# A change to a kernel

A Trainium2 kernel in Tile. Each change is traced through the code before it is run; then its result is given, and at the end why.

## The inputs

From the reference program:

~~~python
D_MODEL = 1024
BATCH = 1
SEQ = 1024
DEPTH = 1
GRID_W = 64
CTX_LEN = 256
N_HEADS = 8
HEAD_DIM = 64
ATTN_W = N_HEADS * HEAD_DIM
WIN_ROWS_MAX = 8
WIN_COLS = 16
FOURIER_GROUPS = 4
FOURIER_GROUP_DIM = 64
FOURIER_W = FOURIER_GROUPS * FOURIER_GROUP_DIM
CONV_W = 256
CONV_K = 31
N_BRANCHES = 3
NORM_EPS = 1e-6
IN_SIZES = (ATTN_W,) * 4 + (FOURIER_W,) * 2 + (CONV_W,) * 3 + (D_MODEL,) * N_BRANCHES
IN_W = sum(IN_SIZES)
kernel_name = 'hybrid_natten_fourier_conformer_prefix_block'
_drawn_inputs = setup_inputs
def setup_inputs(seed: int = 0) -> dict:
    key = jax.random.key(seed)
    ks = jax.random.split(key, 20)
    def nrm(k, shape, s):
        return jax.random.normal(k, shape, jnp.float32) * s
    return {
        'x': nrm(ks[0], (BATCH, SEQ, D_MODEL), 1.0),
        'c': nrm(ks[1], (BATCH, D_MODEL), 1.0),
        'ctx': nrm(ks[2], (BATCH, CTX_LEN, D_MODEL), 1.0),
        'c_ctx': nrm(ks[3], (D_MODEL,), 1.0),
        'w_mod': nrm(ks[4], (DEPTH, D_MODEL, 3 * D_MODEL), 0.5 * D_MODEL ** -0.5),
        'b_mod': nrm(ks[5], (DEPTH, 3 * D_MODEL), 0.01),
        'g_pre': 1.0 + nrm(ks[6], (DEPTH, D_MODEL), 0.02),
        'g_post': 1.0 + nrm(ks[7], (DEPTH, D_MODEL), 0.02),
        'w_in': nrm(ks[8], (DEPTH, D_MODEL, IN_W), D_MODEL ** -0.5),
        'rpb': nrm(ks[9], (DEPTH, N_HEADS, 2 * WIN_ROWS_MAX - 1, 2 * WIN_COLS - 1), 0.5),
        'w_four': nrm(ks[10], (DEPTH, FOURIER_W, FOURIER_W), FOURIER_W ** -0.5),
        'conv_dw': nrm(ks[11], (DEPTH, CONV_K, CONV_W), CONV_K ** -0.5),
        'conv_db': nrm(ks[12], (DEPTH, CONV_W), 0.01),
        'conv_ln_g': 1.0 + nrm(ks[13], (DEPTH, CONV_W), 0.02),
        'conv_ln_b': nrm(ks[14], (DEPTH, CONV_W), 0.01),
        'w_pw': nrm(ks[15], (DEPTH, CONV_W, CONV_W), CONV_W ** -0.5),
        'p_attn': nrm(ks[16], (DEPTH, ATTN_W, D_MODEL), ATTN_W ** -0.5),
        'p_four': nrm(ks[17], (DEPTH, FOURIER_W, D_MODEL), FOURIER_W ** -0.5),
        'p_conv': nrm(ks[18], (DEPTH, CONV_W, D_MODEL), CONV_W ** -0.5),
        'w_out': nrm(ks[19], (DEPTH, D_MODEL, D_MODEL), D_MODEL ** -0.5),
    }
def setup_inputs(seed=0):
    import zlib
    import numpy as np
    out = dict(_drawn_inputs(seed))
    spreads = {}
    factors = {'b_mod': 5.172,
     'g_pre': 6.523,
     'g_post': 25.982,
     'rpb': 5.323,
     'conv_db': 50.985,
     'conv_ln_g': 39.654,
     'conv_ln_b': 64.0}
    for name, (base, spread) in spreads.items():
        noise = np.random.default_rng([zlib.crc32(name.encode()), seed]).standard_normal(out[name].shape)
        drawn = base * np.exp(spread * noise) if base else spread * noise
        out[name] = jnp.asarray(drawn.astype(out[name].dtype))
    for name, factor in factors.items():
        out[name] = (out[name] * factor).astype(out[name].dtype)
    return out
~~~

## The kernel

This version passes the check below. Parts that the changes do not touch are left out, as marked.

~~~python
import math
from contextlib import ExitStack
import numpy as np
import concourse.bass as bass
import concourse.tile as tile
from concourse import mybir
from concourse._compat import with_exitstack
from concourse.masks import make_identity
F32 = mybir.dt.float32
F32R = mybir.dt.float32r
BF16 = mybir.dt.bfloat16
AF = mybir.ActivationFunctionType
ALU = mybir.AluOpType
PSUM = bass.MemoryType.PSUM
DRAM = bass.MemoryType.DRAM
P = 128
D = 1024
T = 1024
TC = 256
KT = D // P
EPS = 1e-6
NEG = -1.0e30
GW = 64
ROWS = T // GW
CONV_K = 31
PADL = CONV_K // 2
RPB_R0 = 5
RPB_ROWS = 26
RPB_PITCH = 32
Q0, K0, V0, GA0, UF0, GF0, CA0, CB0, GC0, SA0, SF0, SC0 = (
    0, 512, 1024, 1536, 2048, 2304, 2560, 2816, 3072, 3328, 4352, 5376,
)
COL_BSH, COL_BSC, COL_GPRE, COL_C, COL_DB, COL_LG, COL_LB, COL_DW = 0, 8, 16, 24, 32, 34, 36, 38
NCOL = COL_DW + 2 * CONV_K
def dap(ap, offset, dims):
    return bass.AP(tensor=ap.tensor, offset=ap.offset + offset, ap=dims)
def f32(ap):
    return ap.bitcast(F32)
@with_exitstack
def block_kernel(ctx: ExitStack, tc: tile.TileContext, x, ctxt, cvec, cctx, wmodt, wgate,
                 rows2, cols, w_in, rpbp, w_four, w_pw, pst, w_out, masks, bdc, bds, dcos, dsin, out):
    nc = tc.nc
    pe, act, dve, pool, sp = nc.tensor, nc.scalar, nc.vector, nc.gpsimd, nc.sync
    def after(later, earlier):
        tc.add_manual_dep(later.ins, earlier.ins.name,
                          mybir.DependencyInfo(mybir.DependencyClass.NoSync, mybir.DependencyReason.DATA),
                          reason="issue order")
    def pools(stack, **kw):
        return stack.enter_context(tc.tile_pool(reuse_waits="tile", **kw))
    dpool = ctx.enter_context(tc.tile_pool(name="dpool", bufs=1, space=DRAM))
    vd = dpool.tile([T + TC, D], F32, name="vd")
    fcd = dpool.tile([8, P, T], F32, name="fcd")
    thd = dpool.tile([16, P, T], F32, name="thd")
    rsd = dpool.tile([1, T], F32, name="rsd")
    wsd = dpool.tile([8, P, 1024], F32, name="wsd")
    cst = ctx.enter_context(tc.tile_pool(name="cst", bufs=1))
    wp = ctx.enter_context(tc.tile_pool(name="wp", bufs=2))
    hstack = ctx.enter_context(ExitStack())
    hp = pools(hstack, name="hp", bufs=1)
    colt = cst.tile([P, NCOL], F32, name="colt")
    sp.dma_start(colt, cols)
    ident = cst.tile([P, P], F32, name="ident")
    make_identity(nc, ident)
    mhalf = cst.tile([P, 1], F32, name="mhalf")
    pool.memset(mhalf, -0.5)
    ones = cst.tile([P, P], F32, name="ones")
    pool.memset(ones, 1.0)
    hb = cst.tile([P, 4], F32, name="hb")
# ... lines 69 to 75 stand in the diff
    held = []
    state = {"raw": 0, "spl": 0}
    def wreq(ap, k, n, parts=1, lo=None):
        wq.append([ap, k, n, None, None, None, parts, lo])
        return len(wq) - 1
    def emit_raw(i):
        while state["raw"] <= min(i, len(wq) - 1):
            e = wq[state["raw"]]
            t = wp.tile([P, e[1], e[2]], F32, tag="raw", bufs=2, name=f"raw{state['raw']}")
            sp.dma_start(t, e[0])
            e[3] = t
            state["raw"] += 1
    def emit_split(i):
        while state["spl"] <= min(i, len(wq) - 1):
            j = state["spl"]
            emit_raw(j)
            e = wq[j]
# ... lines 93 to 103 stand in the diff
                for op, prev in zip(ops, held):
                    after(op, prev)
            state["spl"] += 1
    def wget(i):
        emit_split(i)
        emit_raw(i + 1)
        emit_split(i + 1)
        emit_raw(i + 2)
        return wq[i][4], wq[i][5]
    def wcol(c0, parts=1):
        return wreq(w_in[:, c0:c0 + P].rearrange("(k p) c -> p k c", p=P), KT, P, parts)
    def mm3(ps, wh, wl, mh, ml, start, stop, **kw):
        pe.matmul(ps, wh, mh, start=start, stop=False, **kw)
        pe.matmul(ps, wh, ml, start=False, stop=False, **kw)
        pe.matmul(ps, wl, mh, start=False, stop=stop, **kw)
    def tokens_half(pm, wh, wl, half):
        ps = pm.tile([P, 512], F32, tag="m", name="ps")
        s = slice(half * 512, half * 512 + 512)
        for k in range(KT):
            mm3(ps, wh[:, k], wl[:, k], hh[k][:, s], hl[k][:, s], k == 0, k == KT - 1)
            if k % 2 == 1 and k < KT - 1:
                yield None
        yield ps
    def run(gen):
        ps = None
        for v in gen:
            if v is not None:
                ps = v
        return ps
    def wv(ch, kk):
        return wreq(w_in[kk * 512:(kk + 1) * 512, V0 + ch * 256:V0 + ch * 256 + 256]
                    .rearrange("(k p) c -> p k c", p=P), 4, 256, 2)
    def wdft(m, ch):
        return wreq(m[:, ch * 256:(ch + 1) * 256].rearrange("(k p) c -> p k c", p=P), 4, 256, 2)
    i_s = [[0, 0, 0] for _ in range(8)]
    i_v, i_kc, i_dft = [[0, 0], [0, 0]], [0] * 4, [[0, 0], [0, 0]]
    i_uf = [wcol(UF0 + c * P, 4) for c in range(2)]
    i_cb1 = wcol(CB0 + P)
    for n in range(2):
        for i in range(2):
            i_v[n][i] = wv(n, i)
            i_kc[2 * n + i] = wcol(K0 + (2 * n + i) * P)
    for n in range(4):
        i_dft[n // 2][n % 2] = wdft((dcos, dsin)[n % 2], n // 2)
        if n < 3:
            i_s[n][1] = wcol(SF0 + n * P, 2)
    i_k, i_q, i_ga = [0] * 4, [0] * 4, [0] * 4
    i_k[0], i_q[0] = wcol(K0), wcol(Q0)
    i_s[3][1] = wcol(SF0 + 3 * P)
    i_k[1] = wcol(K0 + P)
    i_p = [0] * 8
    plan = [["s0", "s1", "q1", "s2"], ["k2", "g0", "q2", "s3"], ["k3", "g1", "q3", "s4"],
            ["g2", "s5", "g3", "s6"]]
    for what in sum(plan, []) + ["s7"]:
        n = int(what[1])
        if what[0] == "k":
            i_k[n] = wcol(K0 + n * P)
        elif what[0] == "q":
            i_q[n] = wcol(Q0 + n * P)
        elif what[0] == "g":
            i_ga[n] = wcol(GA0 + n * P)
        else:
            i_s[n][2] = wcol(SC0 + n * P)
    i_f = [wcol(SF0 + d * P) for d in (4, 5)]
    pairs = []
# ... lines 169 to 188 stand in the diff
    pz = pools(stm, name="pz", bufs=2)
    pst0 = pools(st, name="pst0", bufs=2, space=PSUM)
    ps0 = pools(st, name="ps0", bufs=1, space=PSUM)
    sman = ExitStack()
    sman.enter_context(tc.manual_schedule(engines={
        mybir.EngineType.PE, mybir.EngineType.Activation, mybir.EngineType.DVE, mybir.EngineType.Pool,
        mybir.EngineType.SP}))
    H = (slice(0, 512), slice(512, 1024))
    def wide(tag, name):
        return wp.tile([P, KT, P], F32, tag=tag, name=name).rearrange("p k c -> p (k c)")
    def row_load(src, tag):
        r = wide("wlo", f"sr_{tag}")[0:1]
        sp.dma_start(r, src)
        return r, p0.tile([P, D], F32, name=f"sb_{tag}")
    def row_act(b, h, ps):
        act.activation(b[:, H[h]], ps, AF.Tanh, scale=0.5)
    def row_end(b, h, ps):
        dve.scalar_tensor_tensor(out=b[:, H[h]], in0=b[:, H[h]], scalar=1.0, in1=ps, op0=ALU.add, op1=ALU.mult)
    def row_half(r, b, h):
        ps = pst0.tile([P, 512], F32, tag="tp", name="ps")
        pe.matmul(ps, ones[0:1, :], r[:, H[h]], start=True, stop=True)
        row_act(b, h, ps)
        row_end(b, h, ps)
    wts = {}
    def load_mod(kt):
        wts[kt] = []
        for s in range(2):
            if kt < 5:
                t = pz.tile([P, D], F32, tag="wmod", name="wt", bufs=NB)
            else:
                t = p0.tile([P, D], F32, tag=f"x{2 * (kt - 5) + s}", name="wt")
            sp.dma_start(t, wmodt[s * D + kt * P:s * D + (kt + 1) * P, :])
            wts[kt].append(t)
    def modulation(kt, row, av, sv, which=(0, 1)):
        m = pz.tile([P, 1], F32, tag="mm", name="m")
        for s in which:
            jk = pz.tile([P, D], F32, tag="junk", name="jk", bufs=1)
            dve.tensor_tensor_reduce(out=jk, in0=wts[kt][s], in1=row, scale=0.5,
                                     scalar=colt[:, 8 * s + kt:8 * s + kt + 1],
                                     op0=ALU.mult, op1=ALU.add, accum_out=m if s else sv[:, kt:kt + 1])
        if 1 in which:
            dve.scalar_tensor_tensor(out=av[:, kt:kt + 1], in0=m, scalar=1.0,
                                     in1=colt[:, COL_GPRE + kt:COL_GPRE + kt + 1], op0=ALU.add, op1=ALU.mult)
    def norm_load(src, i, pl):
        xt = pl.tile([P, D], F32, tag=f"x{i}", name=f"x{i}")
        sp.dma_start(xt, src[i * P:(i + 1) * P, :])
        return xt
    def norm_scale(xt, pl, jp, jtag, eng=None):
        jk = jp.tile([P, D], F32, tag=jtag, name="sq", bufs=1)
        ms = pl.tile([P, 1], F32, tag="ms", name="ms", bufs=3)
        if eng is dve:
            dve.tensor_tensor_reduce(out=jk, in0=xt, in1=xt, scale=1.0 / D, scalar=EPS, op0=ALU.mult,
                                     op1=ALU.add, accum_out=ms)
        else:
            ss = pl.tile([P, 1], F32, tag="ss", name="ss", bufs=3)
            act.activation(jk, xt, AF.Square, accum_out=ss)
            dve.tensor_scalar(out=ms, in0=ss, scalar1=1.0 / D, scalar2=EPS, op0=ALU.mult, op1=ALU.add)
        rs = pl.tile([P, 1], F32, tag="rs", name="rs", bufs=3)
        pool.tensor_tensor(out=rs, in0=ms, in1=mhalf, op=ALU.pow)
        return lambda: dve.tensor_scalar(out=xt, in0=xt, scalar1=rs, scalar2=None, op0=ALU.mult)
    av = cst.tile([P, KT], F32, name="av")
# ... lines 250 to 254 left out
    c_ps = [[ps0.tile([P, 512], F32, name=f"c{c}_{h}") for h in range(2)] for c in range(3)]
    def w0_load(k):
        w0[k] = [pz.tile([P, 384], F32, tag="w0r", name="wr", bufs=3)]
        sp.dma_start(w0[k][0], w_in[k * P:(k + 1) * P, CA0:CA0 + 384])
    def w0_split(k):
        w0[k] += [pz.tile([P, 384], F32R, tag=f"w0{x}", name=f"w0{x}", bufs=3) for x in "hl"]
        split(*w0[k])
    xT = {}
    def turn(k, h):
# ... lines 264 to 266 left out
        if h == 0:
            if k < 6:
                xT[k] = wide(("raw", "whi", "wlo")[k // 2], f"xT{k}")
# ... lines 270 to 273 left out
        act.copy(xT[k][:, H[h]], tp)
    h32s = {}
    def h_mod(k, h, eng):
        t = h32s[k, h] = pz.tile([P, 512], F32, tag="h32", name="h32", bufs=3)
        src = xT[k][:, H[h]]
# ... lines 279 to 283 left out
    def h_split(k, h, eng=None):
        split(h32s.pop((k, h)), hh[k][:, H[h]], hl[k][:, H[h]], eng)
# ... lines 286 to 288 left out
    def c_part(k, h):
        _, wh, wl = w0[k]
        for lo in range(2):
            for c in range(3):
                cs = slice(c * P, (c + 1) * P)
                if lo:
                    pe.matmul(c_ps[c][h], wh[:, cs], hl[k][:, H[h]], start=False, stop=k == KT - 1)
                else:
                    pe.matmul(c_ps[c][h], wh[:, cs], hh[k][:, H[h]], start=k == 0, stop=False)
                    pe.matmul(c_ps[c][h], wl[:, cs], hh[k][:, H[h]], start=False, stop=False)
# ... lines 299 to 313 left out
    for h in range(2):
        pe.matmul(c_ps[1 + h][1], ones[0:1, :], xrow[0][:, H[h]], start=True, stop=True)
# ... lines 316 to 377 left out
    for k in range(2, KT):
# ... lines 379 to 384 left out
        if k == 4:
            emit_raw(1)
        if k == KT - 1:
            emit_split(0)
# ... lines 389 to 403 left out
    u = [cv.tile([P, T + CONV_K - 1], F32, name=f"u{c}") for c in range(2)]
    cacc = [cva.tile([P, T], F32, name=f"cacc{c}") for c in range(2)]
    for c in range(2):
        pool.memset(u[c][:, 0:PADL], 0.0)
        pool.memset(u[c][:, PADL + T:], 0.0)
# ... lines 409 to 415 left out
    def conv_gen(c):
        for k in range(CONV_K):
            w = dwt[:, c * CONV_K + k:c * CONV_K + k + 1]
            if k == 0:
                dve.tensor_scalar(out=cacc[c], in0=u[c][:, 0:T], scalar1=w,
                                  scalar2=colt[:, COL_DB + c:COL_DB + c + 1], op0=ALU.mult, op1=ALU.add)
            else:
                tc.keep_in_program_order(dve.scalar_tensor_tensor(
                    out=cacc[c], in0=u[c][:, k:k + T], scalar=w, in1=cacc[c], op0=ALU.mult, op1=ALU.add))
# ... lines 425 to 435 left out
    def taps(n):
        for _ in range(n):
# ... lines 438 to 447 left out
    yf = [hcp.tile([P, T], F32, name=f"yf{m}") for m in range(2)]
    fa = pools(bx, name="fa", bufs=1)
    uts = [fa.tile([P, T], F32, tag=f"fold{c}", name=f"ut{c}") for c in range(2)]
# ... lines 451 to 455 left out
    def defer(n, f):
        if now[0] is None:
            f()
        else:
            later.append((now[0] + n, f))
# ... lines 461 to 467 left out
    def gate_tile(wi, pmx, tmp, pre, post):
        wh, wl = wget(wi)
        for h in range(2):
            for ps in tokens_half(pmx, wh, wl, h):
# ... lines 472 to 481 left out
    def col_tile(wi, use):
        wh, wl = wget(wi)
        for h in range(2):
            for v in tokens_half(pm, wh, wl, h):
# ... lines 486 to 488 left out
    def value_part(ch, wi, tiles):
        wh, wl = wget(i_v[ch][wi])
        for t in range(10):
            for kk in range(4):
# ... lines 493 to 497 left out
                mm3(tiles[t // 2][:, t % 2], lh, ll, wh[:, kk], wl[:, kk], k == 0 and t % 2 == 0,
                    k == KT - 1, skip_group_check=True)
            yield
            if wi == 1 and t % 2 == 1:
                for i in range(2):
# ... lines 503 to 506 left out
                    sp.dma_start(vd[(t - 1 + i) * P:(t + i) * P, ch * 512:(ch + 1) * 512],
                                 f32(vs.rearrange("p a b c -> p (a b c)")))
    def context_keys(p):
        wh, wl = wget(i_kc[p])
        ps = pm.tile([P, 256], F32, tag="m", name="ps")
        for k in range(KT):
            mm3(ps, wh[:, k], wl[:, k], ch_[k], cl_[k], k == 0, k == KT - 1)
# ... lines 514 to 517 left out
    def dft_part(ch, i, eo):
        wh, wl = wget(i_dft[ch][i])
        eo.append(pm.tile([P, 2, 256], F32, tag="m", name="eo"))
        for m in range(2):
            ms = slice(m * P, (m + 1) * P)
            for k in range(4):
                mm3(eo[i][:, m], ae[i][0][:, k, ms], ae[i][1][:, k, ms], wh[:, k], wl[:, k], k == 0, k == 3)
# ... lines 525 to 527 left out
        for m in range(2):
# ... lines 529 to 534 left out
            if ch == 0:
                dve.tensor_tensor(out=yf[m][:, T - 1:T - 256:-1], in0=es[:, 1:], in1=pso[:, 1:], op=ALU.add)
            else:
                dve.tensor_tensor(out=yf[m][:, T - 256:T - 512:-1], in0=es, in1=pso, op=ALU.add)
                pool.tensor_copy(yf[m][:, 512:513], edge[m][:, 1:2])
    def put_th(row):
        def use(h, v):
            th = gt.tile([P, 512], F32, tag="gth", name="th")
            act.activation(th, v, AF.Tanh, scale=0.5)
            sp.dma_start(thd[row][:, h * 512:h * 512 + 512], th)
        return use
    hb2 = {}
    def main_b():
# ... lines 548 to 550 left out
        for ch in range(2):
            tiles = [pm.tile([P, 2, 256], F32, tag="m", name="ps") for _ in range(5)]
# ... lines 553 to 561 left out
        for m in range(2):
            sp.dma_start(fcd[4 + m], yf[m])
    main = main_b()
    tap = {"rate": 0.0, "acc": 0.0}
    def adv(n):
        for _ in range(n):
# ... lines 568 to 579 left out
    for k in range(KT):
# ... lines 581 to 586 left out
        split(h32, ch_[k], cl_[k])
# ... lines 588 to 593 left out
    def half_load(src, shape, tag, bp, b2, rtag=None):
        r = b2.tile(shape, F32, tag=rtag or f"cr{tag}", name=f"r_{tag}", bufs=2 if rtag else 1)
        sp.dma_start(r, src)
        hi = bp.tile(shape, F32R, name=f"h_{tag}")
        lo = bp.tile(shape, F32R, name=f"l_{tag}")
        split(r, hi, lo)
        return hi, lo
# ... lines 601 to 603 left out
    ef, of, alt = [], [], []
    def fold(c):
# ... lines 606 to 608 left out
        rev = ut[:, T - 1:512:-1]
# ... lines 610 to 615 left out
        split(e32, eh, el)
        split(o32, oh, ol)
        ef.append((eh, el))
        of.append((oh, ol))
    def fold_alt(c):
# ... lines 621 to 624 left out
        dve.tensor_tensor(out=df, in0=ut[:, 0:T:2], in1=ut[:, 1:T:2], op=ALU.subtract)
        dve.tensor_reduce(out=a32[:, 1:2], in_=df, axis=mybir.AxisListType.X, op=ALU.add)
        ah, al = bp.tile([P, 2], F32R, name=f"ah{c}"), bp.tile([P, 2], F32R, name=f"al{c}")
        split(a32, ah, al)
        alt.append((ah, al))
# ... lines 630 to 634 left out
    for si, (bh_, bl_) in enumerate(((bch, bcl), (bsh, bsl))):
        for k in range(2):
# ... lines 637 to 639 left out
            lo = fa.tile([P, 256], F32R, name=f"wcl{si}{k}")
            split(ps, hi, lo, dve)
            wch[si][k] = (hi, lo)
            adv(2)
    ae = []
    for si, (f, nm) in enumerate(((ef, "a"), (of, "b"))):
        fh = fa.tile([P, 4, 256], F32R, tag="fold0" if si else "foldbh", name=f"{nm}h")
        fl = fa.tile([P, 4, 256], F32R, tag="fold1" if si else "foldbl", name=f"{nm}l")
        for n in range(4):
# ... lines 649 to 652 left out
            split(ps, fh[:, n], fl[:, n], dve)
# ... lines 654 to 656 left out
        ae.append((fh, fl))
    edge = []
    for m in range(2):
# ... lines 660 to 666 left out
        edge.append(ed)
        adv(2)
    for _ in main:
# ... lines 670 to 691 left out
    def bias_base(p, a, h_, ty):
        t = a1.tile([P, 12, 32], F32, tag=f"braw{h_}{ty}", name="braw")
        off = (2 * p + h_) * RPB_ROWS * RPB_PITCH + (RPB_R0 - 4 * a) * RPB_PITCH - 8 * ty
        sp.dma_start(t.rearrange("p a b -> p (a b)"),
# ... lines 696 to 701 left out
    def k_tile(p):
        kst = a1.tile([P, 2, T], F32R, tag="kst", name="kst", bufs=2)
        wh, wl = wget(i_k[p])
        for h in range(2):
            for v in tokens_half(pm, wh, wl, h):
# ... lines 707 to 710 left out
    def q_tile(p):
        wh, wl = wget(i_q[p])
        for h in range(2):
            qd = a1.tile([P, 2, 2, 4, P], F32R, tag="qd", name="qd", bufs=3)
            for v in tokens_half(pm, wh, wl, h):
# ... lines 716 to 731 left out
            kv[p][1].append(qd)
        vc = a1.tile([P, 2, 256], F32R, tag="vc", name="vc", bufs=2)
        sp.dma_start(f32(vc), vd[T:T + TC, p * 256:(p + 1) * 256].rearrange("(b p) e -> p b e", p=P))
# ... lines 735 to 752 left out
    yc = [bp.tile([P, T], F32, name=f"yc{m}") for m in range(2)]
    vs8 = bp.tile([P, 8], F32, name="vs8")
    halves = [slice(h * 512, h * 512 + 512) for h in range(2)]
    def split_ln(src):
        hi = b2.tile([P, 512], F32R, tag="lnh", name="hi", bufs=4)
        lo = b2.tile([P, 512], F32R, tag="lnl", name="lo", bufs=4)
        split(src, hi, lo)
        return hi, lo
    cs = [[split_ln(cacc[c][:, s]) for c in range(2)] for s in halves]
    sqs = [[], []]
    for h, s in enumerate(halves):
# ... lines 764 to 768 left out
        for c in range(2):
# ... lines 770 to 772 left out
            sqs[h].append(split_ln(t))
# ... lines 774 to 784 left out
    sp.dma_start(rsd.rearrange("o (t p) -> p (o t)", p=P), rs8)
    rsb = bp.tile([P, T], F32, name="rsb")
    sp.dma_start(rsb, dap(rsd[0:1, 0:1], 0, [[0, P], [1, T]]))
    adv(7)
    zz = []
    for h, s in enumerate(halves):
        zz.append([])
        for c in range(2):
# ... lines 793 to 799 left out
            zz[h].append(split_ln(z))
    for h, s in enumerate(halves):
        adv(4)
        for m in range(2):
# ... lines 804 to 808 left out
            if h == 1:
                sp.dma_start(fcd[6 + m], yc[m])
    for _ in main:
# ... lines 812 to 816 left out
    attn = [aop.tile([P, T], F32, tag="attn", name="attn0", bufs=2)]
    a2 = pools(ats, name="a2", bufs=2)
    def s_tile(d):
        wh, wl = wget(i_s[d][2])
        for h in range(2):
            for v in tokens_half(pm, wh, wl, h):
                if v is not None:
                    th = a2.tile([P, 512], F32, tag="gth", name="th")
                    act.activation(th, v, AF.Tanh, scale=0.5)
                    sp.dma_start(thd[d][:, h * 512:h * 512 + 512], th)
                yield
    th3 = []
    def ga_tile(p):
        if p == 3:
            wh, wl = wget(i_ga[p])
            for h in range(2):
                for ps in tokens_half(pm, wh, wl, h):
# ... lines 834 to 839 left out
                th3.append(th)
# ... lines 841 to 843 left out
        sp.dma_start(fcd[p], attn[p])
    FILL = {"k": k_tile, "q": q_tile, "s": s_tile, "g": ga_tile}
    live = {}
# ... lines 847 to 854 left out
    def scores(p, a, j, h_):
# ... lines 856 to 858 left out
        r0 = 4 * a
        if h_ == 0:
            vt = a2.tile([P, 3, 256], F32R, tag="vt", name="vt", bufs=2)
            for g in range(3):
                sp.dma_start(f32(vt[0:4 * W, g]),
                             dap(vd[0:1, 0:1], ((r0 + 4 * g) * GW + C) * D + p * 256,
# ... lines 865 to 869 left out
        mov = kst[:, h_].rearrange("p (r c) -> p r c", c=GW)[:, r0:r0 + 12, C:C + W]
# ... lines 871 to 901 left out
    def turn(p, a, j, h_):
        n, kw = 12 * WJ[j], 4 * WJ[j]
        pr, _ = live.pop(("pr", p, a, j, h_))
# ... lines 905 to 917 left out
    def weighted(p, a, j, h_):
        vc = kv[p][2]
        kw = 4 * WJ[j]
        vt, (pt, _) = live["vt", p, a, j], live.pop(("pt", p, a, j, h_))
# ... lines 922 to 954 left out
    for i in range(NU + 4):
        n = i % 16
        if n == 0:
            for _ in cur:
                pass
            if i < NU:
                cur, left = fill_pair(i // 16), 8 * len(plan[i // 16])
                if i > 0:
                    attn.append(aop.tile([P, T], F32, tag="attn", name=f"attn{i // 16}", bufs=2))
# ... lines 964 to 982 left out
        for _ in range(share):
# ... lines 984 to 989 left out
    sp.dma_start(fcd[3], attn[3])
# ... lines 991 to 997 left out
    mgt = [mp.tile([P, 4, T], F32, name=f"mg{i}") for i in range(2)]
    mg = [mgt[d // 4][:, d % 4] for d in range(8)]
    ds = ExitStack()
    gp = pools(ds, name="gp", bufs=1)
    pm = pools(ds, name="pmd", bufs=8, space=PSUM)
    d2s = ExitStack()
    d2 = pools(d2s, name="d2", bufs=5)
    def tmp(name):
        return d2.tile([P, 512], F32, tag="tmp", name=name)
    def slot(i, name):
        return gp.tile([P, T], F32R, tag=f"g{i}", name=name)
    tsum = {n: [slot(4 * i + j, f"t{n}{j}") for j in range(4)] for i, n in enumerate((2, 3, 4))}
    bop = {(1, 1): [(hh[k][:, H[0]], hl[k][:, H[0]]) for k in range(4)],
           (2, 1): [(hh[4 + k][:, H[0]], hl[4 + k][:, H[0]]) for k in range(4)],
           (2, 2): [(hh[4 + k][:, H[1]], hl[4 + k][:, H[1]]) for k in range(4)],
           1: [(hh[k][:, H[1]], hl[k][:, H[1]]) for k in range(4)]}
    for n in (2, 3, 4):
        bop[n] = [(tsum[n][k // 2][:, H[k % 2]], tsum[n][2 + k // 2][:, H[k % 2]]) for k in range(4)]
    MG = (6, 5, 4, 7, 3, 2, 1, 0)
    ts = {}
    def parts(k):
        return [[f32(v) for v in bop[i][k]] for i in ((1, 1), 1, (2, 1), (2, 2))]
    def h_sums(k):
        (b11, l11), (b12, l12), _, (b22, l22) = parts(k)
        for n in (1, 2, 3, 0):
            i = 4 * k + (n - 1) % 4
            ts[n, k] = mg[MG[i // 2]][:, H[i % 2]]
        t0, t1, t2, t3 = (ts[n, k] for n in range(4))
        dve.tensor_tensor(out=t0, in0=b12, in1=l12, op=ALU.add)
        pool.tensor_tensor(out=t2, in0=b22, in1=l22, op=ALU.add)
        dve.tensor_tensor(out=t1, in0=t0, in1=b11, op=ALU.subtract)
        dve.tensor_tensor(out=t1, in0=t1, in1=l11, op=ALU.subtract)
        pool.tensor_tensor(out=t3, in0=t2, in1=t0, op=ALU.subtract)
        dve.tensor_tensor(out=t2, in0=t2, in1=t1, op=ALU.subtract)
    def h_last(k):
        b21, l21 = parts(k)[2]
        t2 = ts[4, k] = ts[2, k]
        pool.tensor_tensor(out=t2, in0=b21, in1=t2, op=ALU.subtract)
        pool.tensor_tensor(out=t2, in0=t2, in1=l21, op=ALU.add)
    def h_split(n, *ks):
        for k in ks:
            split(ts[n, k], *bop[n][k], pool if n == 4 else dve)
    ops = {}
    NP = len(pairs)
    def wtile(nm):
        return [wp.tile([P, KT, P], F32R, tag=t, name=nm) for t in ("whi", "wlo")]
    def put(n, name, src, hl_, j):
        dst = [v[:, 4 * j:4 * j + 4] for v in hl_]
        split(src, *dst, dve)
        ops[n, name] = dst
    def blocks(n):
        if n >= NP:
            c0, c1 = ((n - NP + 4 * i) * P for i in range(2))
            return (mgt[0][:, :, c0:c0 + P], mgt[1][:, :, c0:c0 + P],
                    mgt[0][:, :, c1:c1 + P], mgt[1][:, :, c1:c1 + P])
        r0, r1 = (wq[i][3] for i in pairs[n][2])
        return r0[:, 0:4], r0[:, 4:8], r1[:, 0:4], r1[:, 4:8]
    def prep_a(n):
        if n < NP:
            emit_raw(pairs[n][2][1])
        a11, a12, _, _ = blocks(n)
        c0 = wtile(f"c0{n}")
        put(n, "a11", a11, c0, 0)
        put(n, "a12", a12, c0, 1)
    def wsum(n, i):
        a11, a12, a21, a22 = blocks(n)
        i0, i1, op = ((a21, a22, ALU.add), (ops.get((n, 0)), a11, ALU.subtract), (a11, a21, ALU.subtract),
# ... lines 1065 to 1071 stand in the diff
        put(n, "s1", ops[n, 0], c1, 0)
        put(n, "s2", ops[n, 1], c1, 1)
    def prep_c(n):
        c2 = wtile(f"c2{n}")
        put(n, "s3", ops[n, 2], c2, 0)
        put(n, "s4", ops[n, 3], c2, 1)
    def prep_d(n):
        c3 = (slot(14, f"c3{n}") if n < NP else hp.tile([P, T], F32R, tag="hh7", name=f"c3{n}"))
        c3 = c3.rearrange("p (k c) -> p k c", k=8)
        c3 = c3[:, 0:4], c3[:, 4:8]
        put(n, "a22", blocks(n)[3], c3, 0)
        if n < NP:
            emit_raw(pairs[n][2][1] + 2)
    def product(ps, n, a, b, start):
        ah, al = ops[n, a]
        for k in range(4):
            mm3(ps, ah[:, k], al[:, k], *(bop if n < NP else wop)[b][k], start and k == 0, k == 3, skip_group_check=True)
    def bank(name):
        return pm.tile([P, 512], F32, tag="m", name=name)
    def snap(n, ps, eng, name):
        t = tmp(name) if n < NP else d3.tile([P, 512], F32, name=name, **(dict(tag="tmp", bufs=2) if name == "s5" else dict(tag="c")))
        if eng is act:
            act.copy(t, ps)
        else:
            dve.tensor_copy(t, ps)
        return t
    def emit_th(row, h, src):
        th = d2.tile([P, 512], F32, tag="th", name="th", bufs=2)
        act.activation(th, src, AF.Tanh, scale=0.5)
        sp.dma_start(row[:, H[h]], th)
    def emit_gate(n, i, h, src):
        if n >= NP:
            emit_out(n, i, h, src)
            return
        kind, d, _ = pairs[n]
        s = H[h]
        if kind == "a":
            act.activation(mg[d + i][:, s], src, AF.Tanh, scale=0.5)
        elif kind == "s":
            emit_th(thd[d + i], h, src)
        else:
            th = d2.tile([P, 512], F32, tag="th", name="th", bufs=2)
            act.activation(th, src, AF.Tanh, scale=0.5)
            dve.scalar_tensor_tensor(out=th, in0=th, scalar=1.0, in1=src, op0=ALU.add, op1=ALU.mult)
            pool.tensor_tensor(out=mg[d + i][:, s], in0=mg[d + i][:, s], in1=th, op=ALU.mult)
            sp.dma_start(fcd[d + i][:, s], mg[d + i][:, s])
    def add(n, eng, a, b, name):
        t = tmp(name) if n < NP else a
        eng.tensor_tensor(out=t, in0=a, in1=b, op=ALU.add)
        return t
    px = {}
    def step(n, what):
        if what == "p1":
            px[n, "x"] = bank("x")
            product(px[n, "x"], n, "a11", (1, 1), True)
            px[n, "s1"] = snap(n, px[n, "x"], act, "s1")
        elif what == "p2":
            y = bank("y")
            product(y, n, "a12", (2, 1), True)
            emit_gate(n, 0, 0, add(n, dve, px[n, "s1"], y, "c11"))
        elif what == "p5":
            px[n, "z"] = bank("z")
# ... lines 1134 to 1155 left out
    state["lo"] = dve
    wf = [wget(w) for w in i_f]
    del state["lo"]
# ... lines 1159 to 1182 left out
    prep_c(0)
# ... lines 1184 to 1188 left out
    def stack_load():
        for k in range(8):
            for t, s in zip((hh, hl), H):
                sp.dma_start(f32(t[k][:, H[0]]), fcd[k][:, s])
    def stack_in(*ks):
        for k in ks:
            gh.append(slot(order[2 * k], f"gh{k}"))
            gl.append(slot(order[2 * k + 1], f"gl{k}"))
        for t, s in zip((hh, hl), H):
            for k in ks:
                split(f32(t[k][:, H[0]]), gh[k][:, s], gl[k][:, s], dve)
    def go(n, *what):
        for w in what:
            step(n, w)
    prep_d(0)
    go(0, "p1")
    h_split(3, 2, 3)
    go(0, "p2", "p5")
    h_split(4, 0, 1)
    go(0, "p6")
# ... lines 1209 to 1212 left out
    for r in range(4, 8):
        sp.dma_start(mg[r], fcd[r])
    go(0, "p3")
    go(1, "p1")
    prep_b(1)
    wsum(1, 2)
    wsum(1, 3)
    go(0, "p7", "g7")
    go(1, "p2")
    prep_c(1)
    go(0, "p4")
    prep_d(1)
    for n in range(1, NP):
        more = n + 1 < NP
        if n > 1:
            go(n, "p1", "p2")
        if not more:
            stack_load()
        go(n, "p6")
        if more:
            prep_a(n + 1)
            wsum(n + 1, 0)
            wsum(n + 1, 1)
        else:
            stack_in(0, 1)
            state["lo"] = dve
            emit_split(i_p[0])
        go(n, "p5")
        go(n, "p7")
        if more:
            go(n, "g7")
            prep_b(n + 1)
            wsum(n + 1, 2)
            wsum(n + 1, 3)
        else:
            stack_in(2, 3)
            go(n, "g7")
        go(n, "p3")
        if more:
            prep_c(n + 1)
        else:
            stack_in(4)
        go(n, "p4")
        if more:
            prep_d(n + 1)
    stack_in(5, 6, 7)
    hslot = [f"h{c}{k}" for k in range(KT) for c in "hl"]
    def hw(i, name):
        return hp.tile([P, T], F32, tag=hslot[i], name=name)
    wr = {}
    def load_blocks():
        for b in range(4):
            for j in range(2):
                wr[b, j] = hw(2 * b + j, f"wr{b}{j}")
                r0 = (b // 2) * 512 + j * 256
                sp.dma_start(wr[b, j].rearrange("p (k c) -> p k c", k=2),
                             w_out[r0:r0 + 256, (b % 2) * 512:(b % 2) * 512 + 512].rearrange("(k p) c -> p k c", p=P))
    def wt(n, j, eng):
        i0, i1 = ((1, 0), (3, 4), (3, 1), (2, 5))[n]
        wr[4 + n, j] = hw(8 + 2 * n + j if n < 2 else (2 + j if n == 2 else 12 + j), f"wt{n}{j}") \
            if n != 2 else wr[1, j]
        eng.tensor_tensor(out=wr[4 + n, j], in0=wr[i0, j], in1=wr[i1, j], op=ALU.subtract)
# ... lines 1275 to 1291 stand in the diff
    gate = {}
    gws, grow = {}, []
    def gw_load(k):
        if k < 8:
            t = gws[k] = hw((12, 13, 15)[k % 3], "gw")
            sp.dma_start(t, wgate[k * P:(k + 1) * P, :])
    def gate_rows(k):
        if k == 0:
            act.activation(cth, colt[:, COL_C:COL_C + KT], AF.Tanh, scale=0.5)
            dve.scalar_tensor_tensor(out=csil, in0=cth, scalar=1.0, in1=colt[:, COL_C:COL_C + KT],
                                     op0=ALU.add, op1=ALU.mult)
            dve.tensor_scalar(out=gacc, in0=gws[0], scalar1=csil[:, 0:1], scalar2=None, op0=ALU.mult)
        else:
            dve.scalar_tensor_tensor(out=gacc, in0=gws[k], scalar=csil[:, k:k + 1], in1=gacc,
                                     op0=ALU.mult, op1=ALU.add)
            gw_load(k + 2)
    def grow_load():
        for i in range(2):
            grow.append(hw(12 + i, "grow"))
            sp.dma_start(grow[i], dap(rows2, i * D, [[0, P], [1, D]]))
    def gate_end():
        ggb = gate["ggb"] = hw(15, "ggb")
        for s in H:
            ps = bank("ps")
            pe.matmul(ps, ones, gacc[:, s], start=True, stop=True)
            dve.scalar_tensor_tensor(out=ggb[:, s], in0=ps, scalar=0.5, in1=grow[0][:, s], op0=ALU.mult, op1=ALU.add)
            pool.tensor_tensor(out=ggb[:, s], in0=ggb[:, s], in1=grow[1][:, s], op=ALU.mult)
    thq = {}
    def th_load(d):
        for h in range(2):
            for b in (1, 2):
                t = thq[d, b, h] = tmp("th") if b == 1 else swp.tile([P, 512], F32, tag="sw", name="th")
                sp.dma_start(t, thd[d + 8 * (b == 1)][:, H[h]])
    def project(d):
        wh, wl = wget(i_p[d])
        for h in range(2):
            s = H[h]
            thq[d, 0, h] = mg[d][:, s]
            for b, (k0, k1) in enumerate(((0, 4), (4, 6), (6, 8))):
                ps = bank("ps")
                for k in range(k0, k1):
                    mm3(ps, wh[:, k], wl[:, k], gh[k][:, s], gl[k][:, s], k == k0, k == k1 - 1)
                t = thq[d, b, h]
                dve.scalar_tensor_tensor(out=t, in0=t, scalar=1.0, in1=ps, op0=ALU.add, op1=ALU.mult)
                if b > 0:
                    eng = dve if d == 7 and h == 1 else pool
                    eng.tensor_tensor(out=mg[d][:, s], in0=mg[d][:, s], in1=t, op=ALU.add)
            side(d, h)
    def side(d, h):
        if h == 0 and d < 7:
            th_load(d + 1)
        if (d, h) in GR:
            for k in GR[d, h]:
                gate_rows(k)
        if d == 1:
            wt(0, h, dve)
        elif d == 2:
            wt(1, h, dve)
            wt(2, h, pool)
            if h == 0:
                wstore(0)
        elif d == 3:
            wt(3, h, dve)
            if h == 0:
                wstore(1)
                wstore(2)
        elif d == 4 and h == 0:
            wstore(3)
        elif d == 5 and h == 0:
# ... lines 1361 to 1378 stand in the diff
        gw_load(k)
# ... lines 1380 to 1385 stand in the diff
    yrow = {}
    xts = {}
    def x_load(n):
        for i in range(2):
            t = xts[n, i] = wp.tile([P, D], F32, tag="raw", name="xt", bufs=2)
            r = (n - NP + 4 * i) * P
            sp.dma_start(t, x[r:r + P, :])
    def emit_out(n, i, h, src):
        t = n - NP + 4 * i
        ggb = gate["ggb"]
        sq = d3.tile([P, 512], F32, tag="tmp", name="sq", bufs=2)
        act.activation(sq, src, AF.Square, accum_out=ssum[:, 2 * t + h:2 * t + h + 1])
        if (i, h) == (1, 0):
            y = d3.tile([P, 512], F32, tag="c", name="y")
            dve.tensor_tensor(out=y, in0=src, in1=ggb[:, H[h]], op=ALU.mult)
        else:
            y = src
            pool.tensor_tensor(out=y, in0=y, in1=ggb[:, H[h]], op=ALU.mult)
        yrow[t, h] = y
        if (t, 1 - h) not in yrow:
            return
        v = d3.tile([P, 1], F32, tag="v", name="v", bufs=2)
        dve.tensor_tensor(out=v, in0=ssum[:, 2 * t:2 * t + 1], in1=ssum[:, 2 * t + 1:2 * t + 2], op=ALU.add)
        dve.tensor_scalar(out=v, in0=v, scalar1=1.0 / D, scalar2=16.0 * EPS, op0=ALU.mult, op1=ALU.add)
        rs = d3.tile([P, 1], F32, tag="rs", name="rs", bufs=2)
        pool.tensor_tensor(out=rs, in0=v, in1=mhalf, op=ALU.pow)
        xt = xts[n, i]
        for hh_ in (1 - h, h):
            s = H[hh_]
            dve.scalar_tensor_tensor(out=xt[:, s], in0=yrow[t, hh_], scalar=rs, in1=xt[:, s], op0=ALU.mult, op1=ALU.add)
            sp.dma_start(out[t * P:(t + 1) * P, s], xt[:, s])
    n = NP
    a12 = mgt[1][:, :, 0:P]
    dst = [v[:, 4:8] for v in ops["c0"]]
    for ks in (slice(0, 3), slice(3, 4)):
        split(a12[:, ks], *(v[:, ks] for v in dst), dve)
    ops[n, "a12"] = dst
# ... lines 1423 to 1444 stand in the diff
    wsum(n + 1, 0)
    wsum(n + 1, 1)
    go(n, "p3")
    prep_b(n + 1)
    wsum(n + 1, 2)
    wsum(n + 1, 3)
    prep_c(n + 1)
    go(n, "p4")
    prep_d(n + 1)
    for n in range(NP + 1, NP + 4):
        more = n + 1 < NP + 4
        x_load(n)
        go(n, "p1", "p2")
        go(n, "p6")
        if more:
            prep_a(n + 1)
            wsum(n + 1, 0)
            wsum(n + 1, 1)
        go(n, "p5")
        go(n, "p7")
        go(n, "g7")
        if more:
            prep_b(n + 1)
            wsum(n + 1, 2)
            wsum(n + 1, 3)
        go(n, "p3")
        if more:
            prep_c(n + 1)
        go(n, "p4")
        if more:
            prep_d(n + 1)
    allman.close()
    ds.close()
    ms_.close()
    hstack.close()
def _masks():
    m = np.full((P, 6, 384), NEG, np.float32)
    for a in range(2):
        for jt, (j, W, C) in enumerate(((0, 24, 0), (1, 32, 8), (3, 24, 40))):
            v = m[:, a * 3 + jt, :12 * W].reshape(8, 16, 12, W)
            for r in range(8):
                rs = min(max(8 * a + r - 4, 0), ROWS - 8) - 4 * a
                for c in range(16):
                    cs = min(max(16 * j + c - 8, 0), GW - 16) - C
                    v[7 - r, 15 - c, rs:rs + 8, cs:cs + 16] = 0.0
    return m
def _constants():
    n = np.arange(512)
    ph = 2.0 * np.pi * ((n[:, None] * n[None, :]) % 1024) / 1024.0
    d = np.arange(64)
    pd = 2.0 * np.pi * ((d[:, None] * d[None, :]) % 64) / 64.0
    bc, bs = np.zeros((P, P)), np.zeros((P, P))
    for i in range(2):
        s = slice(64 * i, 64 * i + 64)
        bc[s, s], bs[s, s] = np.cos(pd) / 256.0, np.sin(pd) / 256.0
    return [a.astype(np.float32) for a in (bc, bs, np.cos(ph), np.sin(ph))]
def kernel(**inputs):
    import concourse.bacc as bacc
    from concourse.bass_utils import run_bass_kernel_spmd
    g = {k: np.asarray(v) for k, v in inputs.items()}
    def col(v, n):
        return v.reshape(n, P).T
# ... lines 1507 to 1511 left out
    arrays = {
        "x": g["x"][0], "ctx": g["ctx"][0], "c": g["c"], "c_ctx": g["c_ctx"][None],
        "wmodt": wm[:, :2 * D].T, "wgate": wm[:, 2 * D:],
        "rows2": np.stack([bm[2 * D:], g["g_post"][0]])[None],
        "cols": np.concatenate([col(bm[:D], 8), col(bm[D:2 * D], 8), col(g["g_pre"][0], 8), col(g["c"][0], 8),
                                col(g["conv_db"][0], 2), col(g["conv_ln_g"][0], 2), col(g["conv_ln_b"][0], 2),
                                dw[:, :P].T, dw[:, P:].T], axis=1),
        "w_in": g["w_in"][0], "rpbp": rpbp, "w_four": g["w_four"][0], "w_pw": g["w_pw"][0],
        "pst": np.concatenate([g["p_attn"][0], g["p_four"][0], g["p_conv"][0]]),
        "w_out": g["w_out"][0], "masks": _masks(), "bdc": bc, "bds": bs, "dcos": dc, "dsin": dsn,
# ... lines 1522 to 1524 left out
    for name, a in arrays.items():
        a = np.ascontiguousarray(a)
        feed[f"in_{name}_dram"] = a
        aps.append(nc.dram_tensor(f"in_{name}_dram", a.shape, mybir.dt.from_np(a.dtype), kind="ExternalInput").ap())
    o = nc.dram_tensor("out_0_dram", (T, D), F32, kind="ExternalOutput").ap()
# ... lines 1530 to 1532 left out
    return r.results[0]["out_0_dram"].reshape(1, T, D)
~~~

## The check

Each version is built for the chip and then run in the instruction-level simulator with its race detector on. The run must end, and the outputs must be finite and agree with the reference within bounds. A version can fail by a data race, a semaphore race, a deadlock, NaN or inf, wrong values, a read of memory that it has not written, or a refusal by the build. The simulator fills memory that was never written with NaN and refuses most reads of bytes that still belong to an earlier tile. Tile gives a tile its slot at its first write; tiles of one tag take their slots in the order in which the code first writes them, while other ready work may be reordered; a deadlock over slots is found when the kernel is built.

## Change 1, to the kernel above

~~~diff
--- before.py
+++ after.py
@@ -69,7 +69,6 @@
     dve.tensor_scalar(out=hb, in0=colt[:, COL_LG:COL_LG + 4], scalar1=0.5, scalar2=None, op0=ALU.mult)
     hh = [hp.tile([P, T], F32R, tag=f"hh{k}", name=f"hh{k}") for k in range(KT)]
     hl = [hp.tile([P, T], F32R, tag=f"hl{k}", name=f"hl{k}") for k in range(KT)]
-    WB = (0, 2, 4, 5, 6, 3, 7)
     def split(src, hi, lo, lo_eng=None):
         return act.copy(hi, src), (lo_eng or pool).tensor_tensor(out=lo, in0=src, in1=f32(hi), op=ALU.subtract)
     wq = []
@@ -93,11 +92,8 @@
             if e[6] == 0:
                 state["spl"] += 1
                 continue
-            if len(e) > 8:
-                e[4], e[5] = e[8]()
-            else:
-                e[4] = wp.tile([P, e[1], e[2]], F32R, tag="whi", name=f"whi{j}")
-                e[5] = wp.tile([P, e[1], e[2]], F32R, tag="wlo", name=f"wlo{j}")
+            e[4] = wp.tile([P, e[1], e[2]], F32R, tag="whi", name=f"whi{j}")
+            e[5] = wp.tile([P, e[1], e[2]], F32R, tag="wlo", name=f"wlo{j}")
             for i in range(e[6]):
                 ks = slice(i * e[1] // e[6], (i + 1) * e[1] // e[6])
                 ops = split(e[3][:, ks], e[4][:, ks], e[5][:, ks], e[7] or state.get("lo"))
@@ -169,20 +165,8 @@
     for kind, d, c0 in ([("s", 14, SF0 + 6 * P), ("g", 6, GC0), ("g", 4, GF0)]
                         + [("a", d, SA0 + d * P) for d in range(0, 8, 2)]):
         pairs.append((kind, d, [wcol(c0 + i * P, 0) for i in range(2)]))
-    i_w = []
-    def wblock(i):
-        b, j = WB[i // 2], i % 2
-        ap = (w_out[(b // 2) * 512 + j * 256:(b // 2) * 512 + j * 256 + 256, (b % 2) * 512:(b % 2) * 512 + 512]
-              .rearrange("(k p) c -> p k c", p=P) if b < 4 else
-              wsd[2 * (b - 4) + j].rearrange("p (k c) -> p k c", k=2))
-        i_w.append(wreq(ap, 2, 512))
-        wq[-1].append(lambda: wdst(i))
     for d in range(8):
         i_p[d] = wreq(pst[:, d * P:(d + 1) * P].rearrange("(k p) c -> p k c", p=P), KT, P)
-        for _ in range(2 if d in (4, 5, 6) else 0):
-            wblock(len(i_w))
-    for i in range(6, 14):
-        wblock(i)
     st = ExitStack()
     stm = ExitStack()
     p0 = pools(stm, name="p0", bufs=1)
@@ -1065,7 +1049,7 @@
                       (a12, ops.get((n, 1)), ALU.subtract))[i]
         t = swp.tile([P, 512], F32, tag="sw", name=f"w{i}")
         t = t.rearrange("p (k c) -> p k c", k=4)
-        (pool if n % NP else dve).tensor_tensor(out=t, in0=i0, in1=i1, op=op)
+        (pool if n else dve).tensor_tensor(out=t, in0=i0, in1=i1, op=op)
         ops[n, i] = t
     def prep_b(n):
         c1 = [slot(12 + i, f"c1{n}").rearrange("p (k c) -> p k c", k=8) for i in range(2)]
@@ -1275,17 +1259,27 @@
     def wstore(n):
         for j in range(2):
             sp.dma_start(wsd[2 * n + j], wr[4 + n, j])
-    def wdst(i):
-        tags = (hslot[2 * i:2 * i + 2] if i < 7 else None)
-        if tags:
-            v = [hp.tile([P, T], F32R, tag=t, name=f"wo{i}") for t in tags]
-        else:
-            v = [slot((0, 1, 2, 3, 4, 5, 6, 7, 8, 9, 10, 11, 14, 15)[2 * (i - 7) + c], f"wo{i}") for c in range(2)]
-        v = [t.rearrange("p (k c) -> p k c", k=2) for t in v]
-        wop.setdefault(WK[i // 2], []).extend((v[0][:, k], v[1][:, k]) for k in range(2))
-        return v
-    wop = {}
+    WB = (0, 2, 4, 5, 6, 3, 7)
     WK = ((1, 1), (2, 1), 1, 2, 3, (2, 2), 4)
+    WD = ((6, 7), (2, 3), (0, 1), (12, 13), (4, 5), (10, 11), (8, 9),
+          (8, 9), (6, 7), (10, 11), (14, 15), (0, 1), (2, 3), (4, 5))
+    WL = {8: 0, 9: 1, 10: 2, 11: 3, 12: 4}
+    wop = {k: [None] * 4 for k in WK}
+    wld = {}
+    def wload(i):
+        b, j = WB[i // 2], i % 2
+        r0 = (b // 2) * 512 + j * 256
+        t = wld[i] = (gp.tile([P, T], F32, tag=f"g{WL[i]}", name=f"wl{i}") if i in WL else
+                      wp.tile([P, T], F32, tag="raw", name=f"wl{i}", bufs=2))
+        sp.dma_start(t.rearrange("p (k c) -> p k c", k=2),
+                     w_out[r0:r0 + 256, (b % 2) * 512:(b % 2) * 512 + 512].rearrange("(k p) c -> p k c", p=P)
+                     if b < 4 else wsd[2 * (b - 4) + j].rearrange("p (k c) -> p k c", k=2))
+    def wsplit(i, lo=None):
+        b, j = WB[i // 2], i % 2
+        v = [hp.tile([P, T], F32R, tag=hslot[t], name=f"wo{i}") if i < 7 else slot(t, f"wo{i}") for t in WD[i]]
+        split(wld[i] if i in wld else wr[b, j], *v, lo or dve)
+        for k in range(2):
+            wop[WK[i // 2]][2 * j + k] = tuple(t[:, H[k]] for t in v)
     csil = cst.tile([P, KT], F32, name="csil")
     cth = cst.tile([P, KT], F32, name="cth")
     gacc = hw(14, "gacc")
@@ -1361,18 +1355,15 @@
             grow_load()
         elif d == 6 and h == 0:
             gate_end()
-        if d in (4, 5, 6):
-            if h == 0:
-                emit_split(i_w[2 * (d - 4) + 1])
-                emit_raw(i_p[d + 1] + 1)
-            else:
-                emit_split(i_p[d + 1])
+        for i in WS.get((d, h), ()):
+            wsplit(i)
         if d == 7 and h == 0:
-            emit_split(i_w[6])
-            emit_raw(i_w[8])
+            wload(6)
+            wload(7)
             c0 = wtile("c0o")
             put(NP, "a11", mgt[0][:, :, 0:P], c0, 0)
             ops["c0"] = c0
+    WS = {(4, 0): (0,), (4, 1): (1,), (5, 0): (2,), (5, 1): (4,), (6, 0): (5,), (7, 0): (3,)}
     GR = {(0, 1): (0, 1), (1, 0): (2, 3), (1, 1): (4,), (2, 0): (5,), (2, 1): (6, 7)}
     th_load(0)
     for k in range(3):
@@ -1380,6 +1371,8 @@
     load_blocks()
     for d in range(8):
         project(d)
+    for i in range(8, 13):
+        wload(i)
     d2s.close()
     d3 = pools(ds, name="d3", bufs=4)
     ssum = cst.tile([P, 16], F32, name="ssum")
@@ -1423,22 +1416,24 @@
     wsum(n, 0)
     wsum(n, 1)
     go(n, "p1")
+    wsplit(6)
     prep_b(n)
-    emit_split(i_w[7])
-    go(n, "p2")
+    wload(13)
     wsum(n, 2)
     wsum(n, 3)
-    emit_split(i_w[8])
+    go(n, "p2")
+    wsplit(7)
+    wsplit(8)
+    prep_c(n)
     go(n, "p5")
-    prep_c(n)
-    emit_split(i_w[9])
-    emit_split(i_w[10])
+    wsplit(9)
     go(n, "p6")
-    emit_split(i_w[11])
+    wsplit(10)
+    wsplit(11)
     prep_d(n)
     go(n, "p7")
-    emit_split(i_w[12])
-    emit_split(i_w[13])
+    wsplit(12)
+    wsplit(13)
     x_load(n)
     go(n, "g7")
     prep_a(n + 1)
~~~

### Trace

1. The diff in order.
   - Hunk 1 moves `WB` down the file.
   - Hunk 2 drops the `e[8]` destination hook in `emit_split`, so queue entries always use `whi`/`wlo`.
   - Hunk 3 removes `wblock` and `i_w`. The weight queue now ends at `i_p[7]`.
   - Hunk 4 turns `n % NP` into `n`, which moves one group of `wsum` operations (n = NP) from DVE to Pool.
   - Hunk 5 replaces `wdst` with tables `WB, WK, WD, WL`, `wload(i)` (tags `raw`, `g0`..`g4`) and `wsplit(i)` (hp tags `hslot[t]` for i < 7, gp slots for i >= 7).
   - Hunk 6 replaces the calls in `side` with `WS`.
   - Hunk 7 adds loads 8..12 after the projections.
   - Hunk 8 places splits 6..13 and load 13 around the steps of product NP.

2. `hslot` is `[f"h{c}{k}" for k in range(KT) for c in "hl"]`. Index 0 is hh0, 1 hl0, 2 hh1, 3 hl1, 4 hh2, 5 hl2, up to 15 hl7. Pool `hp` has `bufs=1`, so each tag holds one tile.

3. Contents before the splits. `load_blocks` uses `hw(2 * b + j)`: wr[0,j] in 0,1; wr[1,j] in 2,3; wr[2,j] in 4,5; wr[3,j] in 6,7. `wt(0)` writes wr[4,j] in 8,9. `wt(1)` writes wr[5,j] in 10,11. `wt(2)` writes wr[6,j] in place on 2,3. `wt(3)` writes wr[7,j] in 12,13. `gacc` sits in 14, `grow` takes 12,13 at (5,0), and `ggb` takes 15 at (6,0).

4. Block and key tables. i = 0,1 give b 0, key (1,1); i = 2,3 give b 2, key (2,1); 4,5 give b 4, key 1; 6,7 give b 5, key 2; 8,9 give b 6, key 3; 10,11 give b 3, key (2,2); 12,13 give b 7, key 4. Halves land in `wop[...][2 * j + k]`, so split order within a key does not alter values. The view `t[:, H[k]]` equals the old `rearrange(... k=2)[:, k]`. The names resolve: `WS` is assigned before the loop that calls `project`.

5. Splits in `side`, by hand. (4,0): i = 0 reads wr[0,0] (index 0) and writes indices 6,7. Is wr[3,j] finished? Its readers are `wt(1)` and `wt(2)` at d = 2, and splits 10,11 read `wld` instead. Free.

6. (4,1): i = 1 reads wr[0,1] and writes 2,3, which hold wr[6,j]. `wstore(2)` at (3,0) reads them, and splits 8,9 come from `wsd`. Free once that DMA completes.

7. (5,0): i = 2 reads wr[2,0] (index 4) and writes 0,1. Both are finished by splits 0 and 1. Free.

8. (5,1): i = 4 reads wr[4,0] (index 8) and writes `WD[4] = (4, 5)`. Index 4 held wr[2,0], last read by split 2. Index 5, tag hl2, holds wr[2,1]. Who reads wr[2,1]? `wt(3, 1)` at d = 3, and then `split(wld[i] if i in wld else wr[b, j], ...)` for i = 3, since b = WB[1] = 2, j = 1. Is 3 in `wld`? `wload` is called only for 6..13, so no: split 3 really reads wr[2,1].

9. When does split 3 run? `WS` has `(5, 1): (4,), (6, 0): (5,), (7, 0): (3,)`. Split 3 is traced three half-steps after split 4. The low tile of split 4 has tag hl2, needs its only slot, and gets it when every accessor of wr[2,1] is done, including split 3. Split 4's `lo` operation is on DVE (`lo or dve`) and so is split 3's. With DVE kept in program order, split 4's subtraction waits for wr[2,1]'s release, while split 3's subtraction, one of the reads that release needs, stands behind it.

10. Could split 3 be moved ahead? It writes indices 12,13, held by `grow` until `gate_end` at (6,0), and `gate_end` itself has DVE operations after (5,1). A free scheduler could hop over the blocked subtraction. The kernel enters `tc.manual_schedule` for PE, Activation, DVE, Pool and SP as `sman`, and `allman.close()` stands at the very end after the output products. The line that opens `allman` is left out. Its name and its close point to program order over this section. Between split 4 and split 3 stand the DVE `scalar_tensor_tensor` lines of `project(6)` and `project(7)`, which feed PSUM banks back to PE, so a held DVE stops everything.

11. Does any other line free index 5 early? No release call is printed, and `wr` keeps the same tile for [2,1]; `wt(3)` makes only wr[7,j]. Nothing closes it.

12. Remaining splits. (6,0): i = 5 reads wr[4,1] (index 9) and writes 10,11, holding wr[5,j], last read by `wt(3)` and `wstore(1)`. Free. Split 6 writes 8,9, after splits 4 and 5 have read wr[4,j]. Free in itself.

13. Tag `raw`, two slots: wl6, wl7, wl13, then two x tiles. wl13 needs wl6 released, and `wsplit(6)` precedes `wload(13)`. The first x tile needs wl7 (split 7 precedes), the second wl13 (split 13 precedes `x_load(n)`). In order.

14. gp slots: wl8..wl12 in g0..g4. Split 8 writes 6,7; split 9 writes 10,11; split 10 writes 14,15; split 11 writes 0,1, whose wl8 and wl9 were read by splits 8 and 9; split 12 writes 2,3 after splits 10 and 11; split 13 writes 4,5 after split 12. This half of the table respects every last reader, unlike the pair (4,5) in the first half.

15. DRAM reads: `wsd[2 * (b - 4) + j]` for b 5, 6, 7 gives rows 2..7, stored by `wstore(1)`, `wstore(2)` and `wstore(3)` before `wload(6)`. The addresses match. The Trainium skill's DMA page says a DMA reading what another wrote needs the first one's completion semaphore; `wsd` is a pool tile, so that dependency is tracked.

16. `wsum` on Pool for n = NP reads SBUF tiles `mgt` and writes `swp`, legal operands with no PSUM. `wsplit` also touches SBUF only.

17. Weighing. The one fault is the cycle on tag hl2: split 4 takes the slot of wr[2,1] before split 3 has read it. It holds on every run if the engines keep code order here. The doubt is the unseen `allman` opening; with free reordering the version would likely pass. The forecast is a deadlock over slots, found when the kernel is built.

Verdict before the run: it deadlocks (chance of passing: 8 in 100).

### Result

The version deadlocked.

~~~text
DeadlockException: Deadlock detected!
Tile wo4_8671 (needed by I-8673, InstTensorTensor from kernel.py::73) is waiting for a slot of tag 'hl2' of pool 'hp' (bufs=1); all of that tag's slots are held by wr21_8138.
Tile wo3_8795 (needed by I-8797, InstTensorCopy from kernel.py::73) is waiting for a slot of tag 'hh6' of pool 'hp' (bufs=1); all of that tag's slots are held by grow_8630.
Tile wl7_8801 (needed by I-8802, InstDMACopy from kernel.py::1274) is waiting for a slot of tag 'raw' of pool 'wp' (bufs=2); all of that tag's slots are held by raw62_8588, wl6_8799.
Tile ps_8763 (needed by I-8764, InstMatmult from kernel.py::112) is waiting for a slot of tag 'm' of pool 'pmd' (bufs=8); all of that tag's slots are held by ps_8678, ps_8692, ps_8701, ps_8719, ps_8723, ps_8731, ps_8745, ps_8754.
If the tiles on a line above must be live at the same time, raise bufs= for their tag or give some of them another tag.
  line 1525, in kernel: with tile.TileContext(nc) as tc:
~~~

## Trying a fix

Steps 8 and 9 found this fault: wo4_8671 waits for tag hl2, held by wr21_8138, whose remaining reader, split 3, comes later. A repair can order split 3 after `gate_end` and split 4 after split 3. Reordering `WS` does both and keeps `WD`.

~~~diff
--- before.py
+++ after.py
@@ -1364,5 +1364,5 @@
             put(NP, "a11", mgt[0][:, :, 0:P], c0, 0)
             ops["c0"] = c0
-    WS = {(4, 0): (0,), (4, 1): (1,), (5, 0): (2,), (5, 1): (4,), (6, 0): (5,), (7, 0): (3,)}
+    WS = {(4, 0): (0,), (4, 1): (1,), (5, 0): (2,), (5, 1): (5,), (6, 0): (3,), (7, 0): (4,)}
     GR = {(0, 1): (0, 1), (1, 0): (2, 3), (1, 1): (4,), (2, 0): (5,), (2, 1): (6, 7)}
     th_load(0)
~~~

Split 5 finds tags 10 and 11 finished since (3,1), and split 3 follows `gate_end`, the last reader of `grow`. Split 4 at (7,0) then finds tags 4 and 5 read, and split 6 still follows splits 4 and 5. Every `wop` entry precedes its product. No tile is added. The remaining risk is a second slot cycle around the output products, hidden by this one; the printed order of loads and splits shows none. Chance of passing: 88 in 100.

The patched version passed the check.

The pass confirms that the new order in `WS` builds and gives values within bounds; it was not run on a chip. The patch cures the fault and gives up no part of the change: `WD`, the loads and all fourteen splits stay. It adds no dependency beyond the code order of three splits. Split 4 now comes at `(7, 0)`, and no other line had to change for the check to pass.

## Why change 1 failed

The rule, from the message, is that a tag with `bufs=1` has no slot until its holder is released, and the release needs every reader. A reader that the code places later on an engine already held by that wait can never run.

Before the change the hook `wdst` was fed from the queue: each split read a `raw` tile loaded from `w_out` or `wsd`. No early split read `wr`, so no tile that a split evicted had a later split as its reader.

On a chip. The build stops while the instructions are being ordered, so no program exists and nothing reaches a chip.

The trace in hindsight. The forecast was right. Steps 8 and 9 decided it and hold: they name the tag, its holder and the late reader. Step 10 holds too where it finds that `grow` keeps indices 12,13 until `gate_end`.

Step 10 rested on a left-out line, the opening of `allman`, and inferred code order on DVE from its name and its close. The reported deadlock supports that inference. Whether free reordering would have passed, as steps 10 and 17 suppose, was not run.

The patched version supports steps 13 to 16 and step 12, since it keeps the later splits, the loads, the Pool `wsum` and all of `WD`. It runs split 5 into indices 10,11 at `(5, 1)`, one half-step before the place that step 12 judged. The pass covers these hunks together and tests none of them alone.

To carry over. When a change moves tiles onto single-slot tags through a destination table and a schedule table, list for each destination the last reader of the tile it evicts. Check that this reader does not stand behind the waiting write, on the same engine or through a wait on another, and that its own destination is free by then.
